# A change to a kernel

A Trainium2 kernel in raw Bass. Each change is traced through the code before it is run; then its result is given, and at the end why.

## The inputs

From the reference program:

~~~python
D_MODEL = 2048
BATCH = 1
SEQ = 256
DEPTH = 1
DEC_BATCH = 8
DEC_SEQ = 8
PAST_LEN = 2048
PAGE_SIZE = 128
E_A = D_MODEL // 2
HA = 4
DA = E_A // HA
CHUNK = 128
HB = 4
E_B = D_MODEL // 2
DV = E_B // HB
DK = DV // 2
K_B = HB * DK
GATE_RANK = 16
GATE_TAU = 16.0
GLA_CHUNK = 16
PLE_DIM = 256
EPS = 1e-6
SPLIT_SIZES = (E_A, E_A, E_A, K_B, K_B, E_B, E_B, GATE_RANK, D_MODEL, D_MODEL)
N_IN = sum(SPLIT_SIZES)
kernel_name = "hybrid_gmlp_gla_gated_merge_step"
_drawn_inputs = setup_inputs
def setup_inputs(seed: int = 0) -> dict:
    key = jax.random.key(seed)
    ks = jax.random.split(key, 20)
    f32 = jnp.float32
    nrm = lambda k, shape, scale: jax.random.normal(k, shape, f32) * scale
    return {
        "x_prompt": nrm(ks[0], (BATCH, SEQ, D_MODEL), 1.0),
        "x_sample": nrm(ks[1], (DEC_BATCH, DEC_SEQ, D_MODEL), 1.0),
        "p_prompt": nrm(ks[2], (DEPTH, BATCH, SEQ, PLE_DIM), 1.0),
        "p_sample": nrm(ks[3], (DEPTH, DEC_BATCH, DEC_SEQ, PLE_DIM), 1.0),
        "state_gla": nrm(ks[4], (DEPTH, DEC_BATCH, HB, DK, DV), 0.5),
        "g_pre": 1.0 + nrm(ks[5], (DEPTH, D_MODEL), 0.05),
        "w_in": nrm(ks[6], (DEPTH, D_MODEL, N_IN), D_MODEL ** -0.5),
        "g_v": 1.0 + nrm(ks[7], (DEPTH, E_A), 0.05),
        "w_s": nrm(ks[8], (DEPTH, HA, CHUNK, CHUNK), CHUNK ** -0.5),
        "b_s": 1.0 + nrm(ks[9], (DEPTH, HA, CHUNK), 0.1),
        "w_a2": nrm(ks[10], (DEPTH, GATE_RANK, K_B), GATE_RANK ** -0.5),
        "b_a": nrm(ks[11], (DEPTH, K_B), 0.1),
        "g_o": 1.0 + nrm(ks[12], (DEPTH, HB, DV), 0.05),
        "w_pa": nrm(ks[13], (DEPTH, E_A, D_MODEL), E_A ** -0.5),
        "w_pb": nrm(ks[14], (DEPTH, E_B, D_MODEL), E_B ** -0.5),
        "w_o": nrm(ks[15], (DEPTH, D_MODEL, D_MODEL), D_MODEL ** -0.5),
        "g_post": 1.0 + nrm(ks[16], (DEPTH, D_MODEL), 0.05),
        "w_pg": nrm(ks[17], (DEPTH, D_MODEL, D_MODEL), D_MODEL ** -0.5),
        "w_pe": nrm(ks[18], (DEPTH, PLE_DIM, D_MODEL), PLE_DIM ** -0.5),
    }
def setup_inputs(seed=0):
    import zlib
    import numpy as np
    out = dict(_drawn_inputs(seed))
    spreads = {}
    factors = {}
    for name, (base, spread) in spreads.items():
        noise = np.random.default_rng([zlib.crc32(name.encode()), seed]).standard_normal(out[name].shape)
        drawn = base * np.exp(spread * noise) if base else spread * noise
        out[name] = __import__('jax').numpy.asarray(drawn.astype(out[name].dtype))
    for name, factor in factors.items():
        out[name] = (out[name] * factor).astype(out[name].dtype)
    return out
~~~

## The kernel

This version passes the check below. Parts that the changes do not touch are left out, as marked.

~~~python
from contextlib import ExitStack, contextmanager
import concourse.bass as bass
import numpy as np
from concourse import mybir
F32, F32R, I32 = mybir.dt.float32, mybir.dt.float32r, mybir.dt.int32
ACT = mybir.ActivationFunctionType
ALU = mybir.AluOpType
P = 128
D = 2048
SEQ, CHUNK = 256, 128
DEC_B, DEC_L = 8, 8
DEC = DEC_B * DEC_L
T = SEQ + DEC
EA = EB = D // 2
HA, HB = 4, 4
WAVE = 4
DV, DK = EB // HB, EB // HB // 2
RANK, TAU, EPS = 16, 16.0, 1e-6
PLE = 256
KX = D // P
KE = EA // P
UK = 8
BLK = 32
NBLK = SEQ // BLK
MID = BLK // 2 - 1
GRP = BLK // DEC_L
# ... lines 27 to 29 left out
S_ZB = S_V + KE
S_VA = S_ZB + KE
# ... lines 32 to 39 left out
C_GPRE, C_GV, C_GO, C_BA, C_GPOST, C_PARAMS = 0, KX, KX + KE, KX + 2 * KE, KX + 2 * KE + HB, 2 * KX + 2 * KE + HB
C_ID, C_ONE, C_ATT, C_ATS, C_RESET = 0, P, 2 * P, 3 * P, 3 * P + DEC
C_CONSTS = C_RESET + T
class Tally:
    def __init__(self, sem, value=0):
        self.sem, self.base, self.k = sem, value, 0
    @property
    def value(self):
        return self.base + self.k
    def up(self, ins):
        ins.then_inc(self.sem, 1)
        self.k += 1
    def next(self, eng, n=1):
        self.k += n
        eng.wait_ge(self.sem, self.value)
# ... lines 55 to 65 left out
def build(nc, A, O):
    ctx = ExitStack()
    with ctx:
        XC = 8
        XB = KX // XC
        def sem(name):
            return ctx.enter_context(nc.semaphore(name))
        KB = 1024
# ... lines 74 to 77 left out
        def at(name, off, shape, dtype=F32):
            assert off + int(np.prod(shape[1:])) * 4 <= total, name
            return nc.alloc_sbuf_tensor_at(name, shape, dtype, offset=start + off)
        W0, XG0, M0, Y0, X0, C0 = 0, 48 * KB, 88 * KB, 128 * KB, 168 * KB, 188 * KB
        TB = T * 4
# ... lines 83 to 91 left out
        slot = HB * TB
        squares = at("squares", M0 + 2 * slot, [P, KX, T])
        k_dec = at("k_dec", M0, [P, HB, T])
        cum = at("decay_cum", M0 + slot, [P, HB, T])
        k_64 = at("k_64", M0 + slot, [P, HB, 2, 64])
        k_128 = at("k_128", M0 + slot + 2 * KB, [P, HB, P])
        q_sb = at("q", M0 + 2 * slot, [P, HB, T])
        k_256 = at("k_256", M0 + 2 * slot, [P, HB, SEQ])
        k_sb = at("k", M0 + 3 * slot, [P, HB, T])
        q_mid = at("q_mid", M0 + 4 * slot, [P, HB, T])
        k_mid = at("k_mid", M0 + 5 * slot, [P, HB, T])
        q_dec = at("q_dec", M0 + 6 * slot, [P, HB, T])
        wa2 = at("w_a2_sb", M0 + 7 * slot, [P, HB * DK])
        alr = at("a_lr", M0 + 7 * slot + 2 * KB, [P, T])
        q_64 = at("q_64", M0 + 7 * slot, [P, HB, 2, 64])
        q_128 = at("q_128", M0 + 7 * slot + 2 * KB, [P, HB, P])
        v_x = at("v_stacked", M0 + 4 * slot, [P, DEC_B, DV // P, HB, 4, DEC_L])
        k_x = at("k_stacked", M0 + slot, [P, DEC_B, HB, 4, DEC_L])
        o_sb = at("o", M0 + 2 * slot, [P, KE, T])
# ... lines 111 to 118 stand in the diff
        mhi = at("m_hi", M0, [P, KX, T], F32R)
        mlo = at("m_lo", M0 + 20 * KB, [P, KX, T], F32R)
        vx_t = at("v_stacked_rows", Y0, [P, DEC_B, DV], F32R)
        kx_t = at("k_stacked_rows", Y0 + 8 * KB, [P, DEC_B, DK], F32R)
        v_ts = at("v_tokens_dec", Y0 + 12 * KB, [DEC, EB])
        att_s = at("att_dec", Y0 + 16 * KB, [DEC, HB, DEC])
        st = at("state", Y0 + 17 * KB, [P, HB, DV])
        v_t = at("v_tokens", Y0 + 21 * KB, [P, 2, EB])
        kd_t = at("kd_tokens", Y0 + 29 * KB, [P, 2, HB * DK])
        att0 = at("att0", Y0 + 33 * KB, [P, HB, SEQ])
# ... lines 129 to 136 stand in the diff
        ylo = [at(n, Y0 + o * KB, [P, KE, T], F32R) for n, o in (("ya_lo", 10), ("yb_lo", 30))]
        h_sb = at("h", Y0, [P, KX, T])
        x_sb = at("x_sb", X0, [P, KX, T])
        v_sb = at("v_b", X0, [P, KE, T])
        va_sb = at("v_a", X0, [P, KE, T])
        sp_sb = at("spatial", X0, [P, KE, T])
        zb_gate = at("zb_gate", X0 + 10 * KB, [P, KE, T])
# ... lines 144 to 146 left out
        for name, shape in (("params", [P, C_PARAMS]), ("consts", [P, C_CONSTS]), ("w_s_t", [P, HA, CHUNK]),
                            ("w_s_dec", [DEC, HA, DEC]), ("b_s_sb", [P, HA, CHUNK]), ("decays", [P, HB, 2 * NBLK + 8]),
                            ("r_tok", [P, T]), ("tmp", [P, 4, T]), ("sig", [P, 2, T]), ("warm", [P, 8])):
            small[name] = at(name, off, shape)
            off += -(-int(np.prod(shape[1:])) * 4 // 32) * 32
        par, con, wst, wsb, bs = (small[n] for n in ("params", "consts", "w_s_t", "w_s_dec", "b_s_sb"))
        decays, r_tok, tmp, sig = (small[n] for n in ("decays", "r_tok", "tmp", "sig"))
        ident, ones = con[:, C_ID:C_ID + P], con[:, C_ONE:C_ONE + P]
        def col(c, i):
            return par[:, c + i:c + i + 1]
        def new_tokens(x):
            return x[:, :, SEQ:T].rearrange("p h (b t) -> p b h t", t=DEC_L)
        bank = [ctx.enter_context(nc.psum_tensor(f"bank{b}", [P, 512], F32)) for b in range(8)]
# ... lines 160 to 166 stand in the diff
        Q_BANKS = (6, 7, 0, 1)
        NORM_BANK = 3
        x_loaded = [sem(f"x_loaded{c}") for c in range(XC)]
        x_first, w_first = sem("x_first_loaded"), sem("w_first_loaded")
        hi_first, lo_first = sem("w_first_hi"), sem("w_first_lo")
# ... lines 172 to 175 left out
        units_used = sem("units_used")
        acc_read = sem("acc_read")
# ... lines 178 to 184 left out
        sum_done = sem("sum_done")
        var_ready = sem("var_ready")
        r_ready = sem("r_ready")
# ... lines 188 to 196 left out
        xt_done, xt_copied = sem("stacked_transposed"), sem("stacked_copied")
        ps_done, ps_copied = sem("prompt_state_done"), sem("prompt_state_copied")
        op_done, op_copied = sem("o_prompt_done"), sem("o_prompt_copied")
        q_zeroed, q_ready = sem("q_zeroed"), sem("q_among_zeros_ready")
        oq_done, oq_copied = sem("o_old_states_done"), sem("o_old_states_copied")
# ... lines 202 to 208 stand in the diff
        st_stored, cv_stored = sem("st_stored"), sem("cv_stored")
        sig_done = sem("sig_done")
        gate_ready = sem("gate_ready")
        branch_gated = sem("branch_gated")
# ... lines 213 to 220 left out
        dve_own, act_own, pool_own = sem("dve_own"), sem("act_own"), sem("pool_own")
        block = ctx.enter_context(nc.Block())
        @block.sync
        def _(sp):
# ... lines 225 to 237 left out
            for u in range(4, 8):
                sp.wait_ge(lo_ready, u - 3)
                load_unit(u)
                if u == 5:
                    for dst, name in ((con, "consts"), (wa2, "w_a2_rows"), (wst, "w_s_t"), (wsb, "w_s_dec"),
                                      (bs, "b_s_rows")):
                        sp.dma_start(dst[:], A[name]).then_inc(consts_loaded, 16)
# ... lines 245 to 249 left out
        def _(act):
# ... lines 251 to 258 left out
            def split_hi(s, i=None):
                for half in range(2):
                    q = 2 * (s % 2) + half
                    turn = 16 * ((s + 2) // 2 + 1)
                    used = 2 * (s + 2) + half - 3
                    act.wait_ge(raw_loaded[q], turn if i is None else 16 * i + turn)
                    act.wait_ge(units_used, used if i is None else 4 * i + used)
                    act.activation(whi[:, q], raw[:, q], ACT.Copy).then_inc(hi_ready, 1)
# ... lines 267 to 270 left out
            act.activation(small["warm"][0:1, 1:2], att1[0:1, 0, 0:1], ACT.Copy).then_inc(tables_loaded, 1)
            act.wait_ge(par_loaded, 16)
            for c in range(XC):
                for k in (2 * c, 2 * c + 1):
# ... lines 275 to 278 left out
                    act.activation(xhi[:, k, :], x_sb[:, k, :], ACT.Copy, scale=col(C_GPRE, k)).then_inc(x_rounded, 1)
                    if k == 0:
                        act.wait_ge(w_first, 16)
                        act.activation(whi[:, 0, 0:WAVE], raw[:, 0, 0:WAVE], ACT.Copy).then_inc(hi_first, 1)
                    if k == 1:
                        act.wait_ge(raw_loaded[0], 16)
                        act.activation(whi[:, 0, WAVE:UK], raw[:, 0, WAVE:UK], ACT.Copy).then_inc(hi_ready, 1)
                if c:
# ... lines 287 to 289 left out
                    act.activation(whi[:, c % 4], raw[:, c % 4], ACT.Copy).then_inc(hi_ready, 1)
                act.activation(squares[:, 2 * c:2 * c + 2, :], x_sb[:, 2 * c:2 * c + 2, :], ACT.Square).then_inc(squared, 1)
            def root(n, out, x):
                act.wait_ge(var_ready, n)
                act.activation(out, x, ACT.Sqrt).then_inc(r_ready, 1)
# ... lines 295 to 303 left out
            for t, s in enumerate(range(S_V, S_ZB)):
                split_hi(s)
                if t == 0:
                    act.wait_ge(spans_ready, 4)
                    act.activation(q_dec[:], cum[:], ACT.Exp, scale=1 / TAU).then_inc(exps_ready, 1)
                    act.activation(k_mid[:], q_mid[:], ACT.Exp, scale=-1 / TAU).then_inc(exps_ready, 1)
                if t == 1:
                    act.wait_ge(exps_ready, 2)
                    act.activation(q_mid[:], q_mid[:], ACT.Exp, scale=1 / TAU).then_inc(exps_ready, 1)
                    act.activation(k_dec[:], k_dec[:], ACT.Exp, scale=1 / TAU).then_inc(exps_ready, 1)
            def sigmoid(s):
                act.wait_ge(acc_read, s + 1)
                sig_t.up(act.activation(sig[:, s % 2, :], tmp[:, s % 2, :], ACT.Sigmoid))
            def copy_banks(dst, banks, rows, done):
                for c, b in enumerate(banks):
                    act.activation(dst[:, 512 * c:512 * c + 512], bank[b][0:rows, :], ACT.Copy).then_inc(done, 1)
            def load_s0(b):
                act.dma_start(s0[b][:], A["s0"][b].rearrange("h d v -> d h v")).then_inc(s0_loaded[b], 16)
            def finish(b):
                act.wait_ge(st_ready, HB * (b + 1))
                act.dma_start(O["st_dec"][b].rearrange("h d v -> d h v"), s0[b][:]).then_inc(s0_stored[b], 16)
            for t, s in enumerate(range(S_ZB, S_VA)):
                split_hi(s)
                sigmoid(s)
                if t == 0:
# ... lines 329 to 337 left out
                    for c, dst in enumerate((att0, att1)):
                        act.activation(dst[0:64, :, 64:P], part[64 * c:64 * c + 64], ACT.Copy).then_inc(att_copied, 1)
                    act.activation(att0[:, :, P:SEQ], bank[2][:, :].rearrange("p (h t) -> p h t", h=HB), ACT.Copy)\
                       .then_inc(att_copied, 1)
                if t == 1:
                    for n in (0, 2):
                        for i in range(2):
                            act.activation(v_x[:, :, i, :, n, :].bitcast(F32R), new_tokens(v_sb[:, i::2, :]), ACT.Copy)\
                               .then_inc(x_hi_parts, 1)
                    for n in (0, 1):
                        act.activation(k_x[:, :, :, n, :].bitcast(F32R), new_tokens(k_dec), ACT.Copy)\
                           .then_inc(x_hi_parts, 1)
                    act.wait_ge(kdt_done, 1)
                    copy_banks(kd_t[:].rearrange("p c n -> p (c n)"), (4, 5), P, kdt_copied)
                if t == 5:
                    act.wait_ge(xt_done, 1)
                    copy_banks(vx_t[:].rearrange("p b n -> p (b n)"), (4, 5, 6, 7), P, xt_copied)
                if t == 6:
                    act.wait_ge(xt_done, 2)
                    copy_banks(kx_t[:].rearrange("p b n -> p (b n)"), (2, 3), P, xt_copied)
                    act.wait_ge(ps_done, 1)
                    copy_banks(st[:].rearrange("p h n -> p (h n)"), (4, 5), P, ps_copied)
                    act.wait_ge(ps_copied, 2)
# ... lines 361 to 367 stand in the diff
            for c, s in enumerate(range(S_VA, S_ZA)):
# ... lines 369 to 374 stand in the diff
                    for n in range(GRP):
# ... lines 376 to 392 stand in the diff
                if b == 1:
                    act.wait_ge(o_done, 1)
                    part = bank[3][:, :].rearrange("p (i g h t) -> p i h g t", i=2, g=2, h=HB)
                    for i in range(2):
                        act.activation(o_sb[:, i::2, SEQ:T].rearrange("p h (g t) -> p h g t", g=2), part[:, i],
# ... lines 398 to 418 stand in the diff
                act.activation(yhi[0][:, j, :], tmp[:, 2 + j % 2, :], ACT.Copy).then_inc(y_rounded, 1)
                act.wait_ge(yb_full, j + 1)
                act.activation(yhi[1][:, j, :], o_sb[:, j, :], ACT.Copy, scale=col(C_GO, j)).then_inc(y_rounded, 1)
                if s in O_NORM:
                    root_o(O_NORM.index(s))
            with repeat(act, KX // 2, {sig_t: 4, m_full_t: 2}) as i:
                for b in range(2):
                    for g in range(3):
                        n = 3 * b + g
                        for half in range(2):
# ... lines 429 to 433 left out
                            act.activation(whi[:, q], raw[:, q], ACT.Copy).then_inc(hi_ready, 1)
                        if g < 2:
                            act.wait_ge(acc_read, 6 * i + (S_GATE + n + 1))
                            sig_t.up(act.activation(sig[:, g, :], tmp[:, g, :], ACT.Sigmoid))
                        else:
                            m_full_t.next(act)
                            act.activation(mhi[:, 2 * i + b, :], tmp[:, 2, :], ACT.Copy).then_inc(m_rounded, 1)
# ... lines 441 to 447 left out
            act.activation(p_hi[:], p_raw[:], ACT.Copy).then_inc(p_rounded, 1)
# ... lines 449 to 454 left out
            def round_h(k):
                act.wait_ge(h_full, k + 1)
                act.activation(mhi[:, k, :], h_sb[:, k, :], ACT.Copy).then_inc(h_rounded, 1)
            for n in range(4):
                act.wait_ge(units_used, 2 * S_PE + n + 1)
                for c in range(4):
                    act.activation(pe_out[:, 4 * n + c, :], bank[PE_BANKS[n][c]][:, 0:T], ACT.Copy).then_inc(pe_read, 1)
                act.wait_ge(raw_loaded[n], 16 * (S_PG // 2 + 1))
                act.activation(whi[:, n], raw[:, n], ACT.Copy).then_inc(hi_ready, 1)
                round_h(2 * n)
                round_h(2 * n + 1)
            for c in range(4, KX // 2):
# ... lines 467 to 469 left out
                act.activation(whi[:, q], raw[:, q], ACT.Copy).then_inc(hi_ready, 1)
                round_h(2 * c)
                round_h(2 * c + 1)
            def last_gate(s, b, i=None, used=None, at_=None):
                used = used or 2 * s + 2
                if s >= S_PG + 2:
                    n = S_PE + s - S_PG - 1
                    act.wait_ge(acc_read, n if i is None else 2 * i + n)
                act.wait_ge(units_used, used if i is None else 4 * i + used)
                sig_t.up(act.activation(sig[:, b, :], bank[at_ or b][:, 0:T], ACT.Sigmoid))
            def store(j):
                out_t.next(act)
                act.dma_start(O["y"][:, j, :], pe_out[:, j, :]).then_inc(out_stored, 16)
            for j in range(2):
                split_hi(S_PG + 2 + j)
# ... lines 485 to 488 left out
            with repeat(act, KX // 2 - 3, {sig_t: 2, out_t: 2}) as i:
                for b in range(2):
                    split_hi(S_PG + WAVE + b, i)
                    last_gate(S_PG + WAVE + b, b, i)
                    store(2 * i + (WAVE - 2 + b))
            for j in range(KX - 2, KX):
                last_gate(S_PG + j, j % 2)
                store(j - 2)
# ... lines 497 to 503 stand in the diff
            acc_t = Tally(acc_read)
            sig_t = Tally(sig_done, 2 * KE)
            m_full_t, m_round_t = Tally(m_full), Tally(m_rounded)
            out_t = Tally(out_ready)
            st_t = Tally(st_ready)
            def then(ins):
                own.up(ins)
                dve.wait_ge(dve_own, own.value)
# ... lines 512 to 521 left out
            def variance(out, src, n):
                then(dve.tensor_scalar(out, src, 1.0 / n, EPS, ALU.mult, ALU.add))
                dve.reciprocal(out, out).then_inc(var_ready, 1)
# ... lines 525 to 528 left out
            for c in range(XC):
                for k in (2 * c, 2 * c + 1):
                    dve.wait_ge(x_rounded, k + 1)
                    dve.scalar_tensor_tensor(xlo[:, k, :], x_sb[:, k, :], col(C_GPRE, k), xhi[:, k, :].bitcast(F32),
                                             ALU.mult, ALU.subtract).then_inc(x_split, 1)
# ... lines 534 to 547 left out
                if c == 1:
                    dve.wait_ge(alrw_loaded, 16)
                    dve.wait_ge(par_loaded, 16)
                    dve.tensor_tensor(wr[:], wr_raw[:], par[:, C_GPRE:C_GPRE + KX].unsqueeze(2).to_broadcast([P, KX, BLK]),
                                      ALU.mult).then_inc(alrw_ready, 1)
# ... lines 553 to 555 left out
            dve.tensor_tensor(squares[:, 0, :], squares[:, 0, :], squares[:, 1, :], ALU.add).then_inc(sq_ready, 1)
            dve.wait_ge(consts_loaded, 16 * 5)
            r = r_tok[:, :]
            for s in range(S_K + 2, S_V):
# ... lines 560 to 562 left out
                if s == S_K + 3:
                    dve.wait_ge(sum_done, 1)
                    variance(tmp[:, 0, :], bank[5][:, 0:T], D)
                    dve.wait_ge(r_ready, 1)
# ... lines 567 to 576 left out
                if s == S_Q + 1:
# ... lines 578 to 580 left out
                    dve.wait_ge(dve_own, own.value)
                    dve.scalar_tensor_tensor(cum[:], k_dec[:], -1.0, k_dec[:], ALU.mult, ALU.min)\
                       .then_inc(absneg_ready, 1)
                if s == S_Q + 2:
# ... lines 585 to 589 left out
                    dve.wait_ge(dve_own, own.value)
                if s == S_Q + 3:
# ... lines 592 to 597 left out
                    dve.tensor_copy(q_mid[:, :, SEQ:T], cum[:, :, SEQ:T]).then_inc(spans_ready, 1)
# ... lines 599 to 620 left out
            def gla_inputs(t):
# ... lines 622 to 624 left out
                elif t == 2:
                    dve.wait_ge(exps_ready, 2)
                    dve.tensor_tensor(k_mid[:], k_mid[:], k_sb[:], ALU.mult).then_inc(gla_in, 1)
                    own.up(decayed(q_64[:, :, :, 0:BLK], blk_q[:, :, 2::4, :], None))
                    then(decayed(q_64[:, :, :, BLK:2 * BLK], blk_q[:, :, 3::4, :], 2, NBLK, 4))
                elif t == 3:
                    dve.wait_ge(exps_ready, 4)
                    dve.tensor_tensor(q_mid[:], q_mid[:], q_sb[:], ALU.mult).then_inc(gla_in, 1)
# ... lines 633 to 639 left out
                elif t == 5:
# ... lines 641 to 643 left out
                    dve.wait_ge(dve_own, own.value)
                    decayed(k_256[:, :, 0:P], k_128[:], D128, positions=P).then_inc(gla_in, 1)
                elif t == 6:
                    decayed(k_256[:, :, P:P + 64], k_64[:, :, 1, :], D64 + 3, positions=64).then_inc(gla_in, 1)
                    decayed(k_256[:, :, P + 64:P + 96], blk_k[:, :, 6, :], 7).then_inc(gla_in, 1)
                    dve.tensor_copy(k_256[:, :, P + 96:SEQ], blk_k[:, :, 7, :]).then_inc(gla_in, 1)
# ... lines 650 to 659 left out
            def v_to_tokens(n):
                ct, pf = n // 4, n % 4
                dst = v_t[:, ct // 4, :] if ct < SEQ // BLK else v_ts
                rows = slice(BLK * (ct % 4), BLK * (ct % 4) + BLK)
                dve.transpose(dst[rows, :].rearrange("p (i f) -> p i f", f=P)[:, :, BLK * pf:BLK * pf + BLK],
                              v_sb[BLK * pf:BLK * pf + BLK, :, BLK * ct:BLK * ct + BLK]).then_inc(vt_ready, 1)
            for t, s in enumerate(range(S_ZB, S_VA)):
                split_lo(s)
                gate_input(s, t)
                if t == 0:
# ... lines 670 to 672 left out
                    for c, dst in enumerate((att0, att1)):
                        for h in range(HB):
                            last = dve.copy_predicated(dst[:, h, 0:P], mask, bank[4 + c][:, P * h:P * h + P])
                        last.then_inc(att_masked, 1)
                    for h in range(HB):
                        r0 = DEC * (h % 2)
                        last = dve.copy_predicated(att_s[:, h, :], con[r0:r0 + DEC, C_ATS:C_ATS + DEC].bitcast(I32),
                                                   bank[3][r0:r0 + DEC, DEC * (h // 2):DEC * (h // 2) + DEC])
                    last.then_inc(att_masked, 1)
# ... lines 682 to 687 left out
                    for n in (2, 3):
                        dve.tensor_tensor(k_x[:, :, :, n, :].bitcast(F32R), new_tokens(k_dec), k_x[:, :, :, 0, :],
                                          ALU.subtract).then_inc(x_lo_parts, 1)
                if t == 0:
                    dve.wait_ge(acc_read, S_ZB + 1)
# ... lines 693 to 698 stand in the diff
                dve.wait_ge(kv_done, b + 1)
                dve.wait_ge(oq_done, b + 1)
                for h in range(HB):
# ... lines 702 to 741 stand in the diff
                dve.tensor_tensor(ylo[0][:, j, :], tmp[:, 2 + j % 2, :], yhi[0][:, j, :].bitcast(F32), ALU.subtract)\
                   .then_inc(y_split, 1)
                dve.wait_ge(y_rounded, 2 * j + 2)
                dve.scalar_tensor_tensor(ylo[1][:, j, :], o_sb[:, j, :], col(C_GO, j), yhi[1][:, j, :].bitcast(F32),
                                         ALU.mult, ALU.subtract).then_inc(y_split, 1)
            dve.wait_ge(gate_ready, 2 * KE)
            for j, s in enumerate(range(S_U, S_GATE)):
# ... lines 749 to 754 left out
                acc_t.up(dve.tensor_tensor(tmp[:, j % 2, :], bank[s % 2][:, 0:T], r, ALU.mult))
# ... lines 756 to 758 left out
                dve.wait_ge(acc_read, acc_t.value)
                dve.tensor_tensor(tmp[:, 2 + j % 2, :], tmp[:, j % 2, :], za_gate[:, j, :], ALU.mult).then_inc(y_full, 1)
# ... lines 761 to 763 left out
            dve.wait_ge(y_full, KE)
            dve.wait_ge(y_split, 2 * KE)
            with repeat(dve, KX // 2, {acc_t: 6, sig_t: 4, own: 2, m_full_t: 2, m_round_t: 2}) as i:
                for b in range(2):
# ... lines 768 to 778 left out
                    dve.wait_ge(acc_read, acc_t.value)
# ... lines 780 to 801 left out
            dve.wait_ge(acc_read, acc_t.value)
            dve.tensor_tensor(tmp[:, 0, :], mo_sb[:, KX - 1, :], mo_sb[:, KX - 1, :], ALU.mult).then_inc(sum_last, 1)
            low(3, 2 * S_PE + 4, 2 * S_PE)
            dve.wait_ge(sum_done, 4)
# ... lines 806 to 809 left out
            def h_add(k):
# ... lines 811 to 813 left out
                dve.tensor_tensor(h_sb[:, k, :], h_sb[:, k, :], mo_sb[:, k, :], ALU.add).then_inc(h_full, 1)
# ... lines 815 to 818 left out
            dve.wait_ge(r_ready, 3 + HB)
# ... lines 820 to 832 left out
            def output(j, b):
                sig_t.next(dve)
                acc_t.up(dve.tensor_tensor(tmp[:, b, :], sig[:, b, :], pe_out[:, j, :], ALU.mult))
                dve.wait_ge(acc_read, acc_t.value)
                out_t.up(dve.tensor_tensor(pe_out[:, j, :], tmp[:, b, :], h_sb[:, j, :], ALU.add))
                dve.wait_ge(out_ready, out_t.value)
# ... lines 839 to 849 left out
        def _(pool):
            own = Tally(pool_own)
            def then(ins):
                own.up(ins)
                pool.wait_ge(pool_own, own.value)
# ... lines 855 to 857 left out
            for w, n in ((wst, CHUNK), (wsb, DEC)):
                pool.affine_select(out=w[:], in_=w[:], compare_op=ALU.is_ge, fill=0.0, base=0,
                                   pattern=[[0, HA], [1, n]], channel_multiplier=-1).then_inc(ws_masked, 1)
            def add_squares(x, first, last):
                if first:
                    then(pool.tensor_tensor(v_sum[:, :], x, x, ALU.mult))
                else:
                    then(pool.tensor_tensor(v_sq[:, :], x, x, ALU.mult))
                    add = pool.tensor_tensor(v_sum[:, :], v_sum[:, :], v_sq[:, :], ALU.add)
                    if last:
                        add.then_inc(sq_ready, 1)
                    else:
                        then(add)
            def gate(n, out):
                pool.wait_ge(sig_done, n + 1)
                pool.tensor_tensor(out, tmp[:, n % 2, :], sig[:, n % 2, :], ALU.mult).then_inc(gate_ready, 1)
            for t in range(KE):
                gate(t, zb_gate[:, t, :])
                if t == 0:
                    pool.wait_ge(att_done, 1)
                    pool.memset(q_x[:].bitcast(F32), 0.0).then_inc(q_zeroed, 1)
# ... lines 879 to 885 stand in the diff
                if b == 1:
                    pool.wait_ge(o_copied, 2)
                    pool.wait_ge(st_stored, 16)
                if 1 <= b <= 2:
                    for h in (2 * b - 2, 2 * b - 1):
                        o_h = o_sb[:, 2 * h:2 * h + 2, :]
                        then(pool.tensor_tensor(o_sq[:, h], o_h, o_h, ALU.mult))
                        add = pool.tensor_tensor(o_sum[:, h, :], o_sq[:, h, 0, :], o_sq[:, h, 1, :], ALU.add)
                        add.then_inc(o_squared, 1)
                if b >= 4:
                    pool.wait_ge(sp_read, 4 * (b - 3))
                    pool.wait_ge(gate_ready, KE + b + 1)
                    for i in (2 * b - 8, 2 * b - 7):
                        pool.tensor_tensor(za_gate[:, i, :], za_gate[:, i, :], sp_sb[:, i, :], ALU.mult)\
                            .then_inc(branch_gated, 1)
            for j in range(KE):
                pool.wait_ge(r_ready, 3 + j // 2)
                then(pool.tensor_tensor(o_sb[:, j, :], o_sb[:, j, :], r_o[:, j // 2, :], ALU.mult))
                pool.tensor_tensor(o_sb[:, j, :], o_sb[:, j, :], zb_gate[:, j, :], ALU.mult).then_inc(yb_full, 1)
            pool.wait_ge(acc_read, S_WO + 1)
            then(pool.tensor_tensor(sig[:, 0, :], mo_sb[:, 0, :], mo_sb[:, 0, :], ALU.mult))
            with repeat(pool, KX - 3, {own: 2}) as i:
                pool.wait_ge(acc_read, i + (S_WO + 2))
                then(pool.tensor_tensor(sig[:, 1, :], mo_sb[:, i + 1, :], mo_sb[:, i + 1, :], ALU.mult))
                then(pool.tensor_tensor(sig[:, 0, :], sig[:, 0, :], sig[:, 1, :], ALU.add))
            pool.wait_ge(acc_read, S_WO + KX - 1)
            then(pool.tensor_tensor(sig[:, 1, :], mo_sb[:, KX - 2, :], mo_sb[:, KX - 2, :], ALU.mult))
            pool.tensor_tensor(sig[:, 0, :], sig[:, 0, :], sig[:, 1, :], ALU.add).then_inc(sq_ready, 1)
        @block.tensor
        def _(pe):
            def product(acc, q, hi, lo, k0, first, last, used=True, wait_k=None):
# ... lines 917 to 926 left out
            def step(s, hi, lo, i=None, by=2, free=None, wait_k=None, acc=None):
                if free is not False:
                    n = s - 1 if free is None else free
                    pe.wait_ge(acc_read, n if i is None else by * i + n)
# ... lines 931 to 935 left out
            def sum_partitions(acc, x):
                return pe.matmul(acc, ones, x, start=True, stop=True)
# ... lines 938 to 976 left out
            pe.matmul(bank[5][:, 0:T], ones, squares[:, 0, :], start=True, stop=True).then_inc(sum_done, 1)
            for s in range(S_Q, S_V):
                n = s - S_Q
                if n < 2:
                    step(s, xhi, xlo, acc=bank[Q_BANKS[n]], free=False)
                else:
                    step(s, xhi, xlo, acc=bank[Q_BANKS[n]], free=S_Q)
                if n == 0:
                    pe.wait_ge(alr_ready, 1)
                    pe.wait_ge(acc_read, S_Q)
                    for h in range(HB):
                        m = pe.matmul(bank[2 + h][:, 0:T], wa2[:, DK * h:DK * h + DK], alr[:, :], start=True, stop=True)
                    m.then_inc(logits_done, 1)
# ... lines 990 to 1001 stand in the diff
                m.then_inc(xt_done, 1)
            def o_prompt(n):
                for c in range(4):
                    i = 4 * n + c
                    acc = bank[OP_BANKS[n][c // 2]][:, SEQ * (c % 2):SEQ * (c % 2) + SEQ]
                    v0, v1 = (v_t[:, t, P * i:P * i + P] for t in range(2))
                    pe.matmul(acc[:, 0:P], v0, att0[:, i // 2, 0:P], start=True, stop=True)
                    pe.matmul(acc[:, P:SEQ], v0, att0[:, i // 2, P:SEQ], start=True, stop=False)
                    m = pe.matmul(acc[:, P:SEQ], v1, att1[:, i // 2, :], start=False, stop=True)
                m.then_inc(op_done, 1)
            for t, s in enumerate(range(S_ZB, S_VA)):
                step(s, xhi, xlo)
# ... lines 1014 to 1058 left out
            def sequences(b0):
                for b in (b0, b0 + 1):
                    for h in range(HB):
                        rows = slice(BLK * h, BLK * h + BLK)
# ... lines 1063 to 1065 left out
                for b in (b0, b0 + 1):
                    pe.wait_ge(s0_loaded[b], 16)
                    for h in range(HB):
                        m = pe.matmul(bank[2][BLK * h:BLK * h + BLK, DV * (b // GRP):DV * (b // GRP) + DV], q_x[:, h, b, :],
                                      s0[b][:, h, :], start=b == 0, stop=b % GRP == GRP - 1, skip_group_check=True)
                    m.then_inc(oq_done, 1)
            for c, s in enumerate(range(S_VA, S_ZA)):
                step(s, xhi, xlo)
# ... lines 1074 to 1076 left out
                if c == 1:
# ... lines 1078 to 1080 left out
                    pe.wait_ge(q_ready, GRP)
                if c % 2:
                    if c > 1:
                        pe.wait_ge(st_ready, HB * (c - 1))
                    sequences(c - 1)
            for b, s in enumerate(range(S_ZA, S_U)):
                step(s, xhi, xlo)
# ... lines 1088 to 1094 stand in the diff
                        pe.matmul(part[:, i % 2, :, i // 2, :], v_ts[:, P * i:P * i + P], att_s[:, i // 2, :],
                                  start=i == 0, stop=False, skip_group_check=True)
                    for i in range(2):
                        for g in range(2):
                            m = pe.matmul(bank[3][:, P * (2 * i + g):P * (2 * i + g) + P], oq[:, g, P * i:P * i + P], ident,
                                          start=False, stop=True, skip_group_check=True)
# ... lines 1101 to 1131 stand in the diff
                step(s, xhi, xlo)
            with repeat(pe, KX // 2, {}) as i:
                for b in range(2):
                    for g in range(2):
                        step(S_GATE + 3 * b + g, xhi, xlo, i, 6)
                    s = S_GATE + 3 * b + 2
                    pe.wait_ge(y_split, 2 * KE)
                    pe.wait_ge(acc_read, 6 * i + (s - 1))
# ... lines 1140 to 1142 left out
            step(S_WO, mhi, mlo, wait_k=m_split)
            step(S_WO + 1, mhi, mlo)
            with repeat(pe, KX // 2 - 1, {}) as i:
                for b in range(2):
                    step(S_WO + 2 + b, mhi, mlo, i)
            pe.wait_ge(p_split, 1)
            for n in range(4):
                if n == 1:
                    pe.wait_ge(acc_read, S_PE)
# ... lines 1152 to 1154 left out
                for c in range(4):
                    if n == 0 and c == 2:
# ... lines 1157 to 1159 left out
                        pe.matmul(bank[NORM_BANK][:, 0:T], ones, tmp[:, 0, :], start=False, stop=True)\
                          .then_inc(sum_done, 1)
                    if n == 1 and PE_BANKS[n][c] == NORM_BANK:
                        pe.wait_ge(var_ready, 3 + HB)
# ... lines 1164 to 1194 left out
def constants():
# ... lines 1196 to 1201 left out
    c[:, C_ATS:C_ATS + DEC] = np.tile((s // DEC_L == t // DEC_L) & (t >= s), (P // DEC, 1))
# ... lines 1203 to 1206 left out
def kernel(**inputs):
# ... lines 1208 to 1217 left out
    at = [0]
    def add(w, c):
# ... lines 1220 to 1222 left out
    def add_wave(w, cols):
        for u in range(KX // 2):
            rows = w[2 * u * P:2 * (u + 1) * P].reshape(2, P, -1)
# ... lines 1226 to 1269 left out
    O = {n: nc.dram_tensor(f"out_{n}", s, F32, kind="ExternalOutput").ap() for n, s in outs.items()}
# ... lines 1271 to 1280 left out
~~~

## The check

Each version is built for the chip and then run in the instruction-level simulator with its race detector on. The run must end, and the outputs must be finite and agree with the reference within bounds. A version can fail by a data race, a semaphore race, a deadlock, NaN or inf, wrong values, a read of memory that it has not written, or a refusal by the build. The simulator fills memory that was never written with NaN and refuses most reads of bytes that still belong to an earlier tile. The race detector takes semaphore waits and drains, with what follows from them, as order. Queue order serves between TensorE's matmuls and transposes, except in the row-tile case below; on another engine it does not order a compute instruction's write after an earlier compute instruction's read, whatever the distance. It also counts as data races, when nothing orders them, two engines on one PSUM bank and 32-partition quadrant, reads included; two matmuls from different row tiles of one tiling mode into one bank and quadrant; and two Pool instructions in which different Q7 cores both read or both write the same 16 partitions, the cores being counted from each operand's start partition. A wait on an engine's compute instruction covers its earlier compute instructions. Most reads of SBUF or PSUM bytes last written under another tensor's name are refused, padding included.

## Change 1, to the kernel above

~~~diff
--- before.py
+++ after.py
@@ -111,8 +111,9 @@
         q_x = at("q_among_zeros", M0 + 7 * slot, [P, HB, DEC_B, BLK])
         oq = at("o_old_states", M0 + 5 * slot + 2 * TB, [P, DEC_B // GRP, DV])
         za_gate = at("za_gate", M0, [P, KE, T])
-        va_t = at("va_tokens", M0 + 4 * slot, [P, 2, EA])
-        va_ts = at("va_tokens_dec", M0 + 7 * slot, [DEC, EA])
+        va_t = at("va_tokens", Y0 + 28 * KB, [P, 3, EA])
+        ws_0 = at("w_s_t_0", M0 + 7 * slot, [P, HA, CHUNK])
+        cv = at("v_new", M0 + 7 * slot + 2 * KB, [P, KE, DEC])
         v_sq = at("v_sq", M0 + 5 * slot, [P, T])
         v_sum = at("v_sum", M0 + 5 * slot + TB, [P, T])
         r_o = at("r_o", M0 + 6 * slot, [P, HB, T])
@@ -129,8 +130,9 @@
         att1 = at("att1", Y0 + 37 * KB, [P, HB, P])
         wr_raw = at("w_alr_raw", Y0 + 25 * KB, [P, KX, BLK])
         wr = at("w_alr_scaled", Y0 + 27 * KB, [P, KX, BLK])
-        s0 = [at(f"state_dec{b}", o, [P, HB, DV]) for b, o in
-              enumerate((M0, M0 + 4 * KB, M0 + 4 * slot, Y0 + 17 * KB, *(Y0 + o * KB for o in (24, 28, 32, 36))))]
+        places = [at(f"state_dec{n}", o, [P, HB, DV]) for n, o in
+                  enumerate((Y0 + 24 * KB, M0 + 6 * slot, M0 + 4 * slot, Y0 + 17 * KB, M0, M0 + 4 * KB))]
+        s0 = [places[b % len(places)] for b in range(DEC_B)]
         o_sq = at("o_sq", Y0, [P, HB, 2, T])
         o_sum = at("o_sum", Y0 + 10 * KB, [P, HB, T])
         yhi = [at(n, Y0 + o * KB, [P, KE, T], F32R) for n, o in (("ya_hi", 0), ("yb_hi", 20))]
@@ -160,7 +162,7 @@
         VT_STEPS = (4, 4, 8, 8, 8, 8)
         OP_BANKS = ((6, 7), (2, 3))
         PE_BANKS = ((4, 5, 6, 7), (0, 1, 2, 3), (4, 5, 6, 7), (0, 1, 2, 3))
-        VAT_BANKS = ((2, 3), (6, 7), (2, 3))
+        VAT_STEPS = (0, 0, 0, 0, 4, 4, 4, 4, 0, 3, 5, 5, 3)
         O_NORM = tuple(S_ZA + 5 + 2 * h for h in range(HB))
         D64, D128, DDEC = NBLK, NBLK + 4, NBLK + 5
         PG_BANKS = (4, 5, 6, 7)
@@ -202,7 +204,8 @@
         kv_done, st_ready = sem("kv_done"), sem("st_ready")
         o_done, o_copied = sem("o_done"), sem("o_copied")
         ws_masked = sem("ws_masked")
-        va_normed, vat_done, vat_copied = sem("va_normed"), sem("vat_done"), sem("vat_copied")
+        va_normed, vat_ready = sem("va_normed"), sem("vat_ready")
+        rv_root, ws_scaled = sem("rv_root"), sem("ws_scaled")
         sp_done, sp_read = sem("sp_done"), sem("sp_read")
         s0_loaded = [sem(f"s0_loaded{b}") for b in range(DEC_B)]
         s0_stored = [sem(f"s0_stored{b}") for b in range(DEC_B)]
@@ -361,7 +364,7 @@
                     act.dma_start(O["st_prompt"].rearrange("h d v -> d h v"), st[:]).then_inc(st_stored, 16)
                 if t == 7:
                     copy_o_prompt(0)
-                    for b in range(3):
+                    for b in (2, 4, 5):
                         load_s0(b)
             def root_o(h):
                 root(3 + h, r_o[:, h, :], r_o[:, h, :])
@@ -369,6 +372,7 @@
                 split_hi(s)
                 if c == 0:
                     copy_o_prompt(1)
+                    load_s0(0)
                     act.wait_ge(st_stored, 16)
                     load_s0(3)
                     act.wait_ge(q_zeroed, 1)
@@ -376,17 +380,28 @@
                         act.activation(q_x[:, :, n::GRP, DEC_L * n:DEC_L * n + DEC_L],
                                        q_dec[:, :, SEQ:T].rearrange("p h (b t) -> p h b t", t=DEC_L)[:, :, n::GRP, :],
                                        ACT.Copy).then_inc(q_ready, 1)
-                if c in (1, 2):
-                    for b in (2 * c + 2, 2 * c + 3):
-                        load_s0(b)
+                    act.wait_ge(q_ready, GRP)
+                    load_s0(1)
+                if c in (4, 5):
+                    act.wait_ge(s0_stored[c - 4], 16)
+                    load_s0(c + 2)
                 if c >= 2:
                     finish(c - 2)
             for b, s in enumerate(range(S_ZA, S_U)):
-                split_hi(s)
                 if b == 0:
                     act.wait_ge(oq_done, DEC_B)
                     act.activation(oq[:].rearrange("p g n -> p (g n)"), bank[2][:, :], ACT.Copy).then_inc(oq_copied, 1)
-                    root(2, tmp[:, 2, :], tmp[:, 2, :])
+                split_hi(s)
+                if b == 0:
+                    act.wait_ge(var_ready, 2)
+                    act.activation(tmp[:, 2, 0:DEC + 2], tmp[:, 2, 0:DEC + 2], ACT.Sqrt).then_inc(rv_root, 1)
+                    root(2, tmp[0:DEC, 2, DEC + 2:DEC + 3], tmp[0:DEC, 2, DEC + 2:DEC + 3])
+                    act.wait_ge(ws_masked, 2)
+                    act.wait_ge(rv_root, 1)
+                    act.wait_ge(r_ready, 2)
+                    for n, dst in enumerate((ws_0, wst)):
+                        act.activation(dst[:], wst[:], ACT.Copy, scale=tmp[:, 2, DEC + n:DEC + n + 1]).then_inc(ws_scaled, 1)
+                    act.activation(wsb[:], wsb[:], ACT.Copy, scale=tmp[0:DEC, 2, DEC + 2:DEC + 3]).then_inc(ws_scaled, 1)
                 sigmoid(s)
                 if b == 0:
                     finish(6)
@@ -398,21 +413,15 @@
                                        ACT.Copy).then_inc(o_copied, 1)
                 if b == 1:
                     finish(7)
+                if b == 2:
                     act.wait_ge(va_normed, KE)
-                    act.dma_start(O["cv"].rearrange("i p t -> p i t"), va_sb[:, :, SEQ:T]).then_inc(cv_stored, 16)
-                if b == 2:
-                    act.wait_ge(s0_stored[2], 16)
-                    for t in range(2):
-                        act.wait_ge(vat_done, t + 1)
-                        copy_banks(va_t[:, t, :], VAT_BANKS[t], P, vat_copied)
-                if b == 3:
-                    act.wait_ge(vat_done, 3)
-                    copy_banks(va_ts[:, :], VAT_BANKS[2], DEC, vat_copied)
+                    act.dma_start(O["cv"].rearrange("i p t -> p i t"), cv[:]).then_inc(cv_stored, 16)
                 if s in O_NORM:
                     root_o(O_NORM.index(s))
             act.wait_ge(st_stored, 16)
             for b in range(DEC_B):
                 act.wait_ge(s0_stored[b], 16)
+            act.wait_ge(cv_stored, 16)
             for j, s in enumerate(range(S_U, S_GATE)):
                 split_hi(s)
                 act.wait_ge(y_full, j + 1)
@@ -497,7 +506,6 @@
             store(KX - 2)
             store(KX - 1)
             act.wait_ge(out_stored, 16 * KX)
-            act.wait_ge(cv_stored, 16)
         @block.vector
         def _(dve):
             own = Tally(dve_own)
@@ -693,6 +701,7 @@
                 for n in range(sum(VT_STEPS[:t]), sum(VT_STEPS[:t + 1])):
                     v_to_tokens(n)
             def variance_o(h):
+                dve.wait_ge(s0_stored[DEC_B - 1], 16)
                 dve.wait_ge(sum_done, 3)
                 variance(r_o[:, h, :], bank[4 + h][:, 0:T], DV)
             def new_state(b):
@@ -702,40 +711,61 @@
                     kv = bank[4 + h][:, DV * (b % 2):DV * (b % 2) + DV]
                     st_t.up(dve.scalar_tensor_tensor(s0[b][:, h, :], s0[b][:, h, :],
                                                      decays[:, h, DDEC + b:DDEC + b + 1], kv, ALU.mult, ALU.add))
+            def va_to_tokens(n):
+                tiles = slice(4 * (n // 16), 4 * (n // 16) + 4)
+                pf, ct = n // 4 % 4, n % 4
+                rows, to = slice(BLK * pf, BLK * pf + BLK), slice(BLK * ct, BLK * ct + BLK)
+                x = va_sb[rows, tiles, :].rearrange("p i (c t) -> p i c t", t=BLK)[:, :, ct::4, :]
+                dst = va_t[to, 0:x.shape[2], :].rearrange("p c (i f) -> p i c f", f=P)
+                dve.transpose(dst[:, tiles, :, rows], x).then_inc(vat_ready, 1)
+            def some_to_tokens(step):
+                if VAT_STEPS[step]:
+                    dve.wait_ge(acc_read, S_VA + (4 if step < KE else KE))
+                for n in range(sum(VAT_STEPS[:step]), sum(VAT_STEPS[:step + 1])):
+                    va_to_tokens(n)
             for c, s in enumerate(range(S_VA, S_ZA)):
                 if c >= 2:
                     new_state(c - 2)
+                some_to_tokens(c)
                 split_lo(s)
                 sums(s)
                 acc_t.up(dve.tensor_tensor(va_sb[:, c, :], bank[s % 2][:, 0:T], r, ALU.mult))
             for b, s in enumerate(range(S_ZA, S_U)):
                 if b < 2:
                     new_state(DEC_B - 2 + b)
+                if b < 5:
+                    some_to_tokens(KE + b)
                 split_lo(s)
                 if b == 0:
                     dve.wait_ge(sum_done, 2)
-                    variance(tmp[:, 2, :], bank[2][:, 0:T], EA)
+                    parts = ((slice(0, P), slice(0, DEC + 2)), (slice(0, DEC), slice(DEC + 2, DEC + 3)))
+                    for rows, cols in parts:
+                        own.up(dve.tensor_scalar(tmp[rows, 2, cols], bank[2][rows, cols], 1.0 / EA, EPS, ALU.mult, ALU.add))
+                    dve.wait_ge(dve_own, own.value)
+                    (rows, cols), last = parts
+                    then(dve.reciprocal(tmp[rows, 2, cols], tmp[rows, 2, cols]))
+                    rows, cols = last
+                    dve.reciprocal(tmp[rows, 2, cols], tmp[rows, 2, cols]).then_inc(var_ready, 1)
                 gate_input(s, KE + b)
                 if s in O_NORM:
                     variance_o(O_NORM.index(s))
-                if b == 0:
-                    dve.wait_ge(r_ready, 2)
+                if b == 1:
+                    dve.wait_ge(rv_root, 1)
                     for i in range(KE):
-                        dve.scalar_tensor_tensor(va_sb[:, i, :], va_sb[:, i, :], col(C_GV, i), tmp[:, 2, :],
+                        dve.scalar_tensor_tensor(cv[:, i, :], va_sb[:, i, SEQ:T], col(C_GV, i), tmp[:, 2, 0:DEC],
                                                  ALU.mult, ALU.mult).then_inc(va_normed, 1)
                 if b >= 4:
                     dve.wait_ge(sp_done, b - 3)
-                    if b == 4:
-                        dve.wait_ge(cv_stored, 16)
                     for c in range(2):
                         i = 2 * (b - 4) + c
                         h = i // 2
-                        dve.tensor_tensor(sp_sb[:, i, 0:SEQ].rearrange("p (c t) -> p c t", t=CHUNK),
-                                          bank[2 + c][:, 0:SEQ].rearrange("p (c t) -> p c t", t=CHUNK),
-                                          bs[:, h:h + 1, :].to_broadcast([P, 2, CHUNK]), ALU.add).then_inc(sp_read, 1)
-                        dve.tensor_tensor(sp_sb[:, i, SEQ:T].rearrange("p (c t) -> p c t", t=DEC_L),
-                                          bank[2 + c][:, SEQ:T].rearrange("p (c t) -> p c t", t=DEC_L),
-                                          bs[:, h:h + 1, 0:DEC_L].to_broadcast([P, DEC_B, DEC_L]), ALU.add)\
+                        dve.scalar_tensor_tensor(sp_sb[:, i, 0:SEQ].rearrange("p (c t) -> p c t", t=CHUNK),
+                                                 bank[2 + c][:, 0:SEQ].rearrange("p (c t) -> p c t", t=CHUNK), col(C_GV, i),
+                                                 bs[:, h:h + 1, :].to_broadcast([P, 2, CHUNK]), ALU.mult, ALU.add)\
+                           .then_inc(sp_read, 1)
+                        dve.scalar_tensor_tensor(sp_sb[:, i, SEQ:T].rearrange("p (c t) -> p c t", t=DEC_L),
+                                                 bank[2 + c][:, SEQ:T].rearrange("p (c t) -> p c t", t=DEC_L), col(C_GV, i),
+                                                 bs[:, h:h + 1, 0:DEC_L].to_broadcast([P, DEC_B, DEC_L]), ALU.mult, ALU.add)\
                            .then_inc(sp_read, 1)
             def y_low(j):
                 dve.wait_ge(y_rounded, 2 * j + 1)
@@ -879,7 +909,7 @@
             for c in range(KE):
                 pool.wait_ge(acc_read, S_VA + c + 1)
                 add_squares(va_sb[:, c, :], c == 0, c == KE - 1)
-            for b in range(2):
+            for b in (4, 5):
                 pool.wait_ge(s0_stored[b], 16)
             for b in range(KE):
                 gate(KE + b, za_gate[:, b, :])
@@ -990,12 +1020,6 @@
             with repeat(pe, KE // 2, {}) as i:
                 for b in range(2):
                     step(S_V + b, xhi, xlo, i)
-            def to_tokens(x, t, banks, done):
-                w = P if t < 2 else DEC
-                for i in range(KE):
-                    m = pe.transpose(bank[banks[i // 4]][0:w, P * (i % 4):P * (i % 4) + P],
-                                     x[:, i, P * t:P * t + w], ident)
-                m.then_inc(done, 1)
             def stack_rows(x, banks):
                 for c in range(4 * len(banks)):
                     m = pe.transpose(bank[banks[c // 4]][:, P * (c % 4):P * (c % 4) + P], x[:, P * c:P * c + P], ident)
@@ -1088,7 +1112,12 @@
                 if b == 0:
                     pe.wait_ge(sq_ready, 2)
                     pe.wait_ge(oq_copied, 1)
-                    sum_partitions(bank[2][:, 0:T], v_sum[:, :]).then_inc(sum_done, 1)
+                    sum_partitions(bank[2][:, 0:DEC], v_sum[:, SEQ:T])
+                    for t in range(3):
+                        rows = min(P, T - P * t)
+                        m = pe.matmul(bank[2][0:rows, DEC + t:DEC + t + 1], v_sum[:, P * t:P * t + rows], ones[:, 0:1],
+                                      start=True, stop=True)
+                    m.then_inc(sum_done, 1)
                 if b == 1:
                     part = bank[3][:, :].rearrange("p (i g h t) -> p i g h t", i=2, g=2, h=HB)
                     for i in range(KE):
@@ -1101,31 +1130,23 @@
                     m.then_inc(o_done, 1)
                 if b == 4:
                     pe.wait_ge(o_squared, HB)
-                    pe.wait_ge(vat_copied, 4)
+                    pe.wait_ge(st_ready, HB * DEC_B)
                     for h in range(HB):
                         m = sum_partitions(bank[4 + h][:, 0:T], o_sum[:, h, :])
                     m.then_inc(sum_done, 1)
-                if b == 2:
-                    pe.wait_ge(va_normed, KE)
-                    pe.wait_ge(o_copied, 2)
-                    pe.wait_ge(st_ready, HB * DEC_B)
-                    for t in range(2):
-                        to_tokens(va_sb, t, VAT_BANKS[t], vat_done)
-                if b == 3:
-                    pe.wait_ge(vat_copied, 2)
-                    to_tokens(va_sb, 2, VAT_BANKS[2], vat_done)
                 if b >= 4:
                     if b == 4:
-                        pe.wait_ge(vat_copied, 6)
-                        pe.wait_ge(ws_masked, 2)
+                        pe.wait_ge(vat_ready, sum(VAT_STEPS))
+                        pe.wait_ge(ws_scaled, 3)
+                        pe.wait_ge(o_copied, 2)
                     else:
                         pe.wait_ge(sp_read, 4 * (b - 4))
                     for c in range(2):
                         i = 2 * (b - 4) + c
                         for t in range(2):
                             pe.matmul(bank[2 + c][:, P * t:P * t + P], va_t[:, t, P * i:P * i + P],
-                                      wst[:, i // 2, :], start=True, stop=True)
-                        m = pe.matmul(bank[2 + c][:, SEQ:T], va_ts[:, P * i:P * i + P], wsb[:, i // 2, :],
+                                      (wst if t else ws_0)[:, i // 2, :], start=True, stop=True)
+                        m = pe.matmul(bank[2 + c][:, SEQ:T], va_t[0:DEC, 2, P * i:P * i + P], wsb[:, i // 2, :],
                                       start=True, stop=True)
                     m.then_inc(sp_done, 1)
             for j, s in enumerate(range(S_U, S_GATE)):
~~~

### Trace

Step 1, the hunks in order.
- `va_t` becomes `[P, 3, EA]` at Y0+28 KB. `va_ts` goes. `ws_0` and `cv` are placed at M0+7*slot and 2 KB above it.
- `s0` becomes six `places`, with b=6 reusing place 0 and b=7 place 1.
- `VAT_BANKS` becomes `VAT_STEPS`. Semaphores `vat_done`/`vat_copied` go; `vat_ready`, `rv_root` and `ws_scaled` arrive.
- ACT: loads 2, 4, 5 at t=7, then 0, 3, 1 at c=0, then 6, 7 at c=4, 5. The `oq` copy moves ahead of `split_hi`. Square roots and three scaling copies are added, the `cv` store changes and the `cv_stored` wait moves.
- DVE: `variance_o` gains a wait, transposes of `va_sb` are added, variance runs in two parts, `cv` is written, `sp_sb` is formed with `col(C_GV, i)`.
- Pool waits on `s0_stored` 4, 5.
- PE: small sums in bank 2, no PE transposes of `va_sb`, new waits before the spatial matmuls.

Step 2, addresses. `slot` is 4*320*4 = 5 KB. `va_t` is 12 KB and covers Y0+28 to Y0+40. Places are 4 KB each: Y0+24..28, M0+30..34, M0+20..24, Y0+17..21, M0..4, M0+4..8. `va_t` starts exactly where place 0 ends. `ws_0` is M0+35..37 and `cv` M0+37..39, both inside the old `q_x`; `oq` ends at M0+29.5, below place 1. No pair that is live together overlaps.

Step 3, is `va_t` written while `v_t`, `att0` or `att1` is still read? Its first write is at DVE c=4, after `new_state(2)` waits `kv_done` 3. PE reaches that in `sequences(2)`, after `sequences(0)`, whose `pe.wait_ge(s0_loaded[b], 16)` includes load 0, issued after `copy_o_prompt(1)`. The `o_prompt` reads are therefore over. The wait inside `copy_o_prompt` is left out, but `load_s0(0)` keeps the place behind it that the old Y0+24 load had.

Step 4, reuse of states. ACT c=4 runs `act.wait_ge(s0_stored[c - 4], 16)` and loads 6 into place 0. `finish(0)` was at c=2 and waited `st_ready` 4, which follows `oq_done` 1, so PE, DVE and the store are all finished with place 0. At c=5 state 7 follows `finish(1)` of c=3 likewise. PE needs 6 and 7 only at c=7, and `new_state(1)` at c=3 needs only `sequences(0)` of c=1, so no cycle appears. `load_s0(1)` overwrites `q_dec`, and `act.wait_ge(q_ready, GRP)` precedes it. `r_o` lies on place 1, and `dve.wait_ge(s0_stored[DEC_B - 1], 16)` covers the last user. `za_gate` at M0..10 lies on places 4 and 5, and Pool waits for exactly those stores.

Step 5, the moved `oq` copy: can ACT waiting for `oq_done` 8 before `split_hi(S_ZA)` stall PE? PE reaches that count in `sequences(6)` at c=7. It needs loads 6 and 7, already issued, and `st_ready` 24 from DVE c=7. Its weights were rounded in earlier passes, as `split_hi` works two steps ahead. No stall follows.

Step 6, transposes. For n=0: tiles 0..3, rows 0..31, `ct::4` picks blocks 0, 4, 8 and the source is `[32,4,3,32]`; the destination slice has the same shape. For n=18: tiles 4..7, pf=0, ct=2, blocks 2 and 6, so two chunks. For n=31: pf=3, ct=3, two chunks. Token 128c+32ct+t lands on partition 32ct+t of chunk c. Chunk 2 fills partitions 0..63, which is what `va_t[0:DEC, 2, ...]` reads. `VAT_STEPS` sums to 16+16 = 32, and the first sixteen need only tiles 0..3, available at `acc_read` S_VA+4, a count that DVE itself has made at the end of c=3. The Trainium skill does not say how many free dimensions a VectorE transpose takes; three is a small risk.

Step 7, `sp_sb` shares X0 with `va_sb`. DVE writes it after `sp_done`; PE waited `vat_ready` 32 first, and the last transposes follow the `cv` reads. Pool's reads of `va_sb` end before `sq_ready` 2 and so before `sum_done` 2. Both orders are closed by waits.

Step 8, norm values. Bank 2 columns 0..63 hold the decode sums on every partition; columns 64, 65 hold per-token sums on 128 rows and column 66 on 64 rows. Each matmul is a single start/stop group, so the bit clearing described on the Trainium skill's PSUM page harms nothing: bits are cleared, not data. The two DVE parts read only written cells. `var_ready` rises by one to 2, `rv_root` to 1, `r_ready` to 2, matching the later `3 + h`. Rows of `wst` are source tokens, so scaling by column 64 or 65 gives the right factor, and `g_v` applied on output partitions is right as well. `cv` is stored before `mlo` covers it, by the wait ahead of the S_U loop.

Step 9, the ACT scaling copies. The waits are `ws_masked` 2, `rv_root` 1 and `r_ready` 2. Then:
`for n, dst in enumerate((ws_0, wst)):`
`act.activation(dst[:], wst[:], ACT.Copy, scale=...).then_inc(ws_scaled, 1)`.
Trip n=0 reads all of `wst` and writes `ws_0`. Trip n=1 reads `wst` and writes `wst` in place. Does anything order the n=1 write after the n=0 read? The only increment between them is `ws_scaled`, and ACT never waits on it; its sole waiter is PE with 3. All three earlier waits were met before n=0 was issued. The check says that queue order outside TensorE does not order a write after an earlier read, whatever the distance. The kernel itself fences the same shape elsewhere: `k_mid` is formed from `q_mid`, then `act.wait_ge(exps_ready, 2)` stands before `q_mid` is overwritten. Here no such line exists, so two ACT accesses to all 2 KB per partition of `wst` are unordered on every schedule.

Step 10, the remaining places. `wsb` in place is a single instruction and no earlier ACT instruction reads it. The old DMA and Pool writers of `wst` are covered by `ws_masked`. `tmp[:, 2]` as scale is read by ACT and next written by DVE in the S_U loop, after `sp_done`, which follows `ws_scaled` 3. Banks 4 to 7 wait `st_ready` 32, and bank 3 waits `o_copied` 2.

Step 11, weighing. The `wst` read followed by the `wst` overwrite on ACT lacks a wait and does not depend on timing; the values would likely come out right, but the race detector should report it. The transpose's dimension count is the only other doubt, as a build refusal. The forecast is a data race on `w_s_t` at the second scaling copy.

Verdict before the run: it fails with a data race (chance of passing: 6 in 100).

### Result

The version passed the check. It also gave the right result on a Trainium2 chip.

## Why change 1 passed

A near version failed with a data race:

~~~text
RaceCondition: Single-core race (core 0)
READ(v_a_113) without proper synchronization with prior op WRITE(v_a_113) which is DVE instruction #219, but this READ is only synchronized with DVE instructions through #216.
Prior Instruction I-1512 : DVE TensorTensor wait:S[units_used]>=56 out=[dt.float32@v_a_113_set+960:[[2560, 128], [1, 320]]] in=[dt.float32@bank1_set:[[512, 128], [1, 320]], dt.float32@r_tok_123_set:[[320, 128], [1, 320]]] op=AluOpType.mult  update:S[acc_read]++1
Current Instruction I-1519 : DVE StreamTranspose out=[dt.float32@va_tokens_79_set:[[3072, 32], [128, 4], [1024, 3], [1, 32]]] in=[dt.float32@v_a_113_set:[[2560, 32], [320, 4], [128, 3], [1, 32]]]  update:S[vat_ready]++1
~~~

From that version to this one:

~~~diff
--- before.py
+++ after.py
@@ -422,4 +422,5 @@
             for b in range(DEC_B):
                 act.wait_ge(s0_stored[b], 16)
+            act.wait_ge(cv_stored, 16)
             for j, s in enumerate(range(S_U, S_GATE)):
                 split_hi(s)
@@ -506,5 +507,4 @@
             store(KX - 1)
             act.wait_ge(out_stored, 16 * KX)
-            act.wait_ge(cv_stored, 16)
         @block.vector
         def _(dve):
@@ -702,4 +702,5 @@
                     v_to_tokens(n)
             def variance_o(h):
+                dve.wait_ge(s0_stored[DEC_B - 1], 16)
                 dve.wait_ge(sum_done, 3)
                 variance(r_o[:, h, :], bank[4 + h][:, 0:T], DV)
@@ -719,4 +720,6 @@
                 dve.transpose(dst[:, tiles, :, rows], x).then_inc(vat_ready, 1)
             def some_to_tokens(step):
+                if VAT_STEPS[step]:
+                    dve.wait_ge(acc_read, S_VA + (4 if step < KE else KE))
                 for n in range(sum(VAT_STEPS[:step]), sum(VAT_STEPS[:step + 1])):
                     va_to_tokens(n)
@@ -907,5 +910,5 @@
                 pool.wait_ge(acc_read, S_VA + c + 1)
                 add_squares(va_sb[:, c, :], c == 0, c == KE - 1)
-            for b in range(2):
+            for b in (4, 5):
                 pool.wait_ge(s0_stored[b], 16)
             for b in range(KE):
~~~

The easiest break is DVE reading its own fresh writes. `va_to_tokens` transposes four tiles of `va_sb` at once, and the last of them was written by the preceding `acc_t.up(dve.tensor_tensor(va_sb[:, c, :], ...))` on the same engine. The rule is in the message and on the Trainium skill's VectorE page: consecutive DVE instructions do not make a same-engine read after write safe; a semaphore wait does.

The line that holds is `dve.wait_ge(acc_read, S_VA + (4 if step < KE else KE))`. Steps 4 to 7 need tiles 0 to 3, so 4 counts; steps 9 to 12 need tiles 4 to 7, the last of which is the eighth write, so `KE`. Step 8 has no transposes in `VAT_STEPS` and skips the wait.

The near version lacks this wait. It also differs in the place of the `cv_stored` wait, in the `s0_stored` wait of `variance_o` and in the states that Pool waits for, but its message is about none of these. The message names the write I-1512 at `v_a_113_set+960`, which is 3*320, tile 3, and the read I-1519, a StreamTranspose over four tiles and three chunks. The write is DVE instruction #219, while the read was synchronized only through #216. In the passing version the increment of `acc_read` rides on that write, and the wait covers it and DVE's earlier instructions.

The trace in hindsight. The forecast was wrong. Step 9 failed: it took the loop `for n, dst in enumerate((ws_0, wst)):` to be a certain race because no wait parts the n=0 read of `wst` from the n=1 write. The passing version still has that pair, and the detector did not report it. The worded rule on a write after an earlier read points the other way, so the run and that wording disagree here. A likely reason is that n=1 itself reads the whole of `wst` before writing the same range element by element; no message confirms it. The pages also call ScalarE's queue strict FIFO. The step leaned on the `exps_ready` wait elsewhere, which shows that a fence was written there, not that one is required here.

Step 6 quoted the decisive count but called it one "that DVE itself has made", without asking whether the last `va_sb` write had completed; the printed `wait_ge` closes that. Its doubt over three free dimensions is answered by the StreamTranspose in the message, which was built.

To carry over. When a new instruction of an engine other than TensorE reads what that same engine has just written, as these transposes do, find the wait or explicit drain that covers the last writer (here the wait on that writer's own increment) and check that it covers every tile read.
